# A change to a kernel

A Trainium2 kernel in Tile for eight cores. Each change is traced through the code before it is run; then its result is given, and at the end why.

## The inputs

From the reference program:

~~~python
D_MODEL = 2048
BATCH = 1
SEQ = 256
DEPTH = 1
MLA_HEADS = 8
Q_LORA = 512
KV_LORA = 512
QK_NOPE = 128
QK_ROPE = 64
V_DIM = 128
ROPE_THETA = 10000.0
Q_BLOCK = 128
DIL_HEADS = 8
DIL_DIM = 128
DIL_PATTERNS = ((128, 1), (512, 4), (2048, 16))
DIL_BLOCK = 64
N_BRANCH = 2
D_FF = -(-8 * D_MODEL // (3 * 256)) * 256
RMS_EPS = 1e-6
NEG_INF = -1e30
D_IN = Q_LORA + KV_LORA + QK_ROPE + 3 * DIL_HEADS * DIL_DIM + N_BRANCH * D_MODEL
kernel_name = "hybrid_mla_dilated_gated_encoder"
_drawn_inputs = setup_float32
def setup_float32(seed: int = 0) -> dict:
    key = jax.random.key(0)
    ks = jax.random.split(key, 22)
    def dense(k, fan_in, fan_out):
        return jax.random.normal(k, (DEPTH, fan_in, fan_out), jnp.float32) * fan_in ** -0.5
    def gain(k, n):
        return 1.0 + 0.05 * jax.random.normal(k, (DEPTH, n), jnp.float32)
    return {
        "x": jax.random.normal(ks[0], (BATCH, SEQ, D_MODEL), jnp.float32),
        "g_mix": gain(ks[1], D_MODEL),
        "w_in": dense(ks[2], D_MODEL, D_IN),
        "b_gate": 0.02 * jax.random.normal(ks[3], (DEPTH, N_BRANCH * D_MODEL), jnp.float32),
        "g_cq": gain(ks[4], Q_LORA),
        "w_uq": dense(ks[5], Q_LORA, MLA_HEADS * (QK_NOPE + QK_ROPE)),
        "g_ckv": gain(ks[6], KV_LORA),
        "w_ukv": dense(ks[7], KV_LORA, MLA_HEADS * (QK_NOPE + V_DIM)),
        "g_q_nope": gain(ks[8], QK_NOPE),
        "g_q_rope": gain(ks[9], QK_ROPE),
        "g_k_nope": gain(ks[10], QK_NOPE),
        "g_k_rope": gain(ks[11], QK_ROPE),
        "g_q_dil": gain(ks[12], DIL_DIM),
        "g_k_dil": gain(ks[13], DIL_DIM),
        "w_o_mla": dense(ks[14], MLA_HEADS * V_DIM, D_MODEL),
        "w_o_dil": dense(ks[15], DIL_HEADS * DIL_DIM, D_MODEL),
        "w_o": dense(ks[16], D_MODEL, D_MODEL),
        "g_ffn": gain(ks[17], D_MODEL),
        "w_gate_up": dense(ks[18], D_MODEL, 2 * D_FF),
        "w_down": dense(ks[19], D_FF, D_MODEL),
    }
def setup_float32(seed=0):
    import zlib
    import numpy as np
    out = dict(_drawn_inputs(seed))
    spreads = {}
    factors = {'g_mix': 3.71,
     'b_gate': 8.0,
     'g_cq': 8.0,
     'g_ckv': 8.0,
     'g_q_nope': 8.0,
     'g_q_rope': 8.0,
     'g_k_nope': 8.0,
     'g_k_rope': 8.0,
     'g_q_dil': 8.0,
     'g_k_dil': 8.0,
     'g_ffn': 7.393}
    for name, (base, spread) in spreads.items():
        noise = np.random.default_rng([zlib.crc32(name.encode()), seed]).standard_normal(out[name].shape)
        drawn = base * np.exp(spread * noise) if base else spread * noise
        out[name] = __import__('jax').numpy.asarray(drawn.astype(out[name].dtype))
    for name, factor in factors.items():
        out[name] = (out[name] * factor).astype(out[name].dtype)
    return out
def setup_inputs():
    return {k: jnp.asarray(v).astype(jnp.bfloat16) for k, v in setup_float32(0).items()}
~~~

## The kernel

This version passes the check below.

~~~python
import numpy as np
from concourse import mybir
import concourse.bass as bass
from concourse.libnrt import TRN2_NUM_CORES_PER_NODE
from concourse.replica_groups import get_cc_xor_peer_info
F32 = mybir.dt.float32
F16 = mybir.dt.float16
BF = mybir.dt.bfloat16
ACT = mybir.ActivationFunctionType
ALU = mybir.AluOpType
AX = mybir.AxisListType
EPS = 1e-6
CORES = ("core_a", "core_b", "hbm")
def input_shard_spec():
    col = (None, None, CORES)
    return {
        "w_uq": col,
        "w_ukv": col,
        "w_o_mla": col,
        "w_o_dil": col,
        "w_o": col,
        "w_down": col,
        "g_ffn": (None, CORES),
    }
def _consts():
    inv = (np.float32(10000.0) ** (-np.arange(0, 64, 2, dtype=np.float32) / np.float32(64))).astype(np.float32)
    ang = np.arange(256, dtype=np.float32)[:, None] * inv[None, :]
    cos, sin = np.cos(ang).astype(np.float32), np.sin(ang).astype(np.float32)
    rope = np.concatenate([cos, cos, -sin, sin], axis=1).reshape(2, 128, 128).transpose(1, 0, 2).reshape(128, 256).astype(np.float16)
    d = np.abs(np.arange(128)[:, None] - np.arange(384)[None, :] + 128)
    cnt = (d <= 64).astype(np.float64) + (d % 4 == 0) + (d % 16 == 0)
    bias = np.stack([
        np.where(cnt > 0, -(2.0 ** -(h + 1)) * d + np.log(np.maximum(cnt, 1)), -1e30) for h in range(8)
    ]).astype(np.float32)
    return np.eye(128, dtype=np.float16), np.ascontiguousarray(rope), np.ascontiguousarray(bias)
def kernel(tc, ins, outs):
    with tc.manual_schedule(engines={mybir.EngineType.PE, mybir.EngineType.SP, mybir.EngineType.Activation, mybir.EngineType.DVE, mybir.EngineType.Pool}):
        _kernel(tc, ins, outs)
def _kernel(tc, ins, outs):
    nc = tc.nc
    out = outs[0]
    id_np, rope_np, bias_np = _consts()
    id_d = nc.inline_tensor(id_np, name="id_tab")
    rope_d = nc.inline_tensor(rope_np, name="rope_tab")
    bias_d = nc.inline_tensor(bias_np, name="bias_tab")
    PE, V, A, G = nc.tensor, nc.vector, nc.scalar, nc.gpsimd
    with tc.sbuf_pool(name="sb", bufs=1) as sb, tc.psum_pool(name="ps", bufs=1) as pp:
        def ps(bank, shape, dt=F32):
            return pp.tile(shape, dt, name=f"ps{bank}", tag=f"b{bank}")
        SYNC = mybir.DependencyInfo(mybir.DependencyClass.Sync, mybir.DependencyReason.DATA)
        id16 = sb.tile([128, 128], F16, name="id16")
        xt = sb.tile([128, 2, 2048], BF, name="xt", tag="wo")
        xv = ins["x"][0].rearrange("(b p) c -> p b c", p=128)
        nc.sync.dma_start(out=xt[:, 0, :], in_=xv[:, 0, :])
        A.dma_start(out=id16[:], in_=id_d[:, :])
        A.dma_start(out=xt[:, 1, :], in_=xv[:, 1, :])
        vec = sb.tile([16, 128], BF, name="vec")
        vec2 = sb.tile([18, 128], BF, name="vec2")
        rows = lambda n: ins[n][0].rearrange("(a b) -> a b", b=128)
        A.dma_start(out=vec[:], in_=rows("g_mix"))
        pid = nc.sync.partition_id()
        par = V.partition_id() % 2
        own, other = par * 128, (1 - par) * 128
        G.dma_start(out=vec2[0:4, :], in_=rows("g_cq"))
        G.dma_start(out=vec2[4:8, :], in_=rows("g_ckv"))
        for i, n in enumerate(("g_q_dil", "g_k_dil", "g_q_nope", "g_k_nope")):
            G.dma_start(out=vec2[8 + i:9 + i, :], in_=rows(n))
        G.dma_start(out=vec2[12:14, :], in_=rows("g_ffn"))
        grow = sb.tile([1, 128], BF, name="grow")
        G.dma_start(out=grow[:, 0:64], in_=ins["g_q_rope"][0:1, :])
        G.dma_start(out=grow[:, 64:128], in_=ins["g_k_rope"][0:1, :])
        win = ins["w_in"][0].rearrange("(k p) c -> p k c", p=128)
        wc = sb.tile([128, 16, 128], BF, name="wc", tag="wc")
        reg = sb.tile([128, 15360], BF, name="reg")
        wqk = reg[:, 0:4096].rearrange("p (k c) -> p k c", k=8)
        wv = reg[:, 4096:6144].rearrange("p (k c) -> p k c", k=8)
        wg = reg[:, 7168:15360].rearrange("p (k s c) -> p k s c", k=16, s=2)
        wkr = sb.tile([128, 16, 8], BF, name="wkr")
        wuq = sb.tile([128, 4, 192], BF, name="wuq")
        wukv = sb.tile([128, 4, 256], BF, name="wukv")
        bias = sb.tile([128, 384], F32, name="bias")
        rope = sb.tile([128, 2, 128], F16, name="rope")
        wod = sb.tile([128, 8, 256], BF, name="wod")
        woa = sb.tile([128, 8, 256], BF, name="woa", tag="woa")
        xr = sb.tile([128, 2, 256], BF, name="xr")
        wgu0 = sb.tile([128, 16, 2, 320], BF, name="wgu0")
        wgu1 = reg[:, 0:12288].rearrange("p (k s c) -> p k s c", k=16, s=2)
        wdn = sb.tile([128, 8, 5, 256], BF, name="wdn")
        done = []
        W = 4
        def load(out, in_, after=None):
            d = nc.sync.dma_start(out=out, in_=in_)
            if len(done) >= W:
                tc.add_manual_dep(d.ins, done[-W].ins.name, SYNC, reason="queue depth")
            if after is not None:
                tc.add_manual_dep(d.ins, after.ins.name, SYNC, reason="queue order")
            done.append(d)
        def halves(n=2):
            return [slice(h * (16 // n), (h + 1) * (16 // n)) for h in range(n)]
        for ks in halves():
            load(wc[:, ks, :], win[:, ks, bass.ds(pid * 128, 128)])
        bg = ins["b_gate"][0].rearrange("(s c) -> s c", s=2)
        load(vec2[14:18, :], bg[:, bass.ds(pid * 256, 256)].rearrange("s (a b) -> s a b", b=128))
        def load_pair(dst, j, after=None):
            load(dst, win[:, bass.ds(pid % 2 * 8, 8), bass.ds(pid // 2 * 256 + (1088 + 1024 * j), 256)], after)
        def load_g(s, h, after=None):
            load(wg[:, halves()[h], s, :], win[:, halves()[h], bass.ds(pid * 256 + (4160 + 2048 * s), 256)], after)
        load_pair(wqk[:, :, 0:256], 0)
        load(wkr[:], win[:, :, bass.ds(pid * 8 + 1024, 8)])
        load_pair(wqk[:, :, 256:512], 1)
        load(wuq[:], ins["w_uq"][0].rearrange("(k p) c -> p k c", p=128))
        qkm = sb.tile([128, 4, 256], F16, name="qkm")
        epsc = sb.tile([128, 1], F32, name="epsc")
        ones = sb.tile([128, 128], F32, name="ones")
        onesb = sb.tile([128, 128], BF, name="onesb")
        warm = sb.tile([128, 512], BF, name="warm")
        V.memset(warm[:], 0.0)
        V.memset(epsc[:], EPS)
        V.memset(ones[:], 1.0)
        V.memset(onesb[:], 1.0)
        V.memset(qkm[:], 0.0)
        A.preload_act_table_set("natural_log_exp_and_others")
        idbf = sb.tile([128, 128], BF, name="idbf")
        call = sb.tile([128, 8, 128], F32, name="call")
        call16 = call[:].bitcast(F16)
        callb = call[:].bitcast(BF)
        cst = sb.tile([128, 8, 18], F32, name="cst")
        stall = sb.tile([128, 8, 2], F32, name="stall")
        oall = [sb.tile([128, 8, 256], BF, name=f"oall{i}") for i in range(2)]
        zall = [sb.tile([128, 8, 256], BF, name=f"zall{i}") for i in range(2)]
        h2 = sb.tile([128, 2, 8, 256], BF, name="h2")
        a5 = sb.tile([128, 8, 256], BF, name="a5")
        o2 = sb.tile([64, 8, 256], BF, name="o2")
        rqk = sb.tile([128, 2, 2, 128], F16, name="rqk")
        rv = sb.tile([128, 2, 128], F16, name="rv")
        h2all = [h2[:, i] for i in range(2)]
        aall = [oall[0][:], oall[1][:], zall[0][:], zall[1][:], callb, a5[0:64]]
        outall = [h2[:, i] for i in range(2)]
        stages = [call, cst, stall, *oall, *zall, h2, a5, o2, rqk, rv]
        with tc.collective(replica_groups=[list(range(8))], shared_outs=[d[:] for d in stages], sems=20) as cc:
            nsem = [0]
            def gather(dst, src):
                sem = cc.sems[nsem[0]]
                nsem[0] += 1
                inc = cc.remote_dma_broadcast_einops(dst, src, remote_sem=sem, repeat="R p f -> S p R f")
                cc.wait_inc(sem, inc, acquire=[dst])
            def swap(dst, src):
                sem = cc.sems[nsem[0]]
                nsem[0] += 1
                for arm in tc.SwitchCoreId([mybir.EngineType.Pool], n=TRN2_NUM_CORES_PER_NODE):
                    peer = get_cc_xor_peer_info(arm.logical, 1, node_id_4=arm.node_id_4)
                    cc.remote_dma(dst, src, remote_sem=sem, pid=peer.peer_pid, routing_id=peer.peer_routing_id, dma_engine_mask=peer.peer_dma_mask)
                cc.wait_inc(sem, 16, acquire=[dst])
            def keep_warm(bank, n):
                p = ps(bank, [128, 512])
                for _ in range(n):
                    PE.matmul(p[:], warm[:, 0:128], warm[:], start=True, stop=True)
            keep_warm(6, 10)
            hT = sb.tile([128, 16, 256], F16, name="hT")
            sx = sb.tile([128, 2, 2], F32, name="sx")
            rx = sb.tile([128, 2], F32, name="rx")
            dg = sb.tile([128, 2, 128], F16, name="dg")
            jka = sb.tile([128, 1024], BF, name="jka", tag="jka")
            jkv = sb.tile([128, 1152], BF, name="jkv", tag="jkv")
            def squares(tb, n):
                A.activation(jka[:, 0:n], xt[:, tb, 0:n], ACT.Square, accum_out=sx[:, tb, 0:1])
                V.scalar_tensor_tensor(jkv[:, 0:2048 - n], xt[:, tb, n:2048], 1.0, xt[:, tb, n:2048], ALU.mult, ALU.mult, accum_out=sx[:, tb, 1:2])
            def diag(tb):
                V.scalar_tensor_tensor(rx[:, tb:tb + 1], sx[:, tb, 0:1], 2048 * EPS, sx[:, tb, 1:2], ALU.add, ALU.add)
                A.activation(rx[:, tb:tb + 1], rx[:, tb:tb + 1], ACT.Ln, scale=1.0 / 2048)
                A.activation(rx[:, tb:tb + 1], rx[:, tb:tb + 1], ACT.Exp, scale=-0.5)
                A.mul(dg[:, tb, :], id16[:], rx[:, tb:tb + 1])
            def turn(tb, q, on_v):
                ts = slice(tb * 128, (tb + 1) * 128)
                p_x = ps(tb * 4 + q, [128, 4, 128])
                for j in range(4):
                    k = q * 4 + j
                    PE.matmul(p_x[:, j, :], xt[:, tb, k * 128:(k + 1) * 128], dg[:, tb, :], start=True, stop=True)
                if on_v:
                    V.tensor_tensor(hT[:, q * 4:q * 4 + 4, ts], p_x[:], gm[:, q * 4:q * 4 + 4].unsqueeze(2).broadcast_to([128, 4, 128]), ALU.mult)
                else:
                    for j in range(4):
                        k = q * 4 + j
                        A.mul(hT[:, k, ts], p_x[:, j, :], gm[:, k:k + 1])
            squares(0, 1024)
            diag(0)
            V.tensor_copy(idbf[:], id16[:])
            p_v = ps(7, [128, 16], BF)
            PE.transpose(p_v[:], vec[:], idbf[0:16, 0:16])
            gm = sb.tile([128, 16], F32, name="gm")
            squares(1, 960)
            V.tensor_copy(gm[:], p_v[:])
            diag(1)
            turn(0, 0, True)
            turn(0, 1, False)
            turn(0, 2, True)
            turn(0, 3, False)
            keep_warm(6, 4)
            turn(1, 0, True)
            turn(1, 1, False)
            turn(1, 2, True)
            turn(1, 3, True)
            def hsta(k, tb):
                return hT[:, k, tb * 128:(tb + 1) * 128]
            p_c = ps(0, [128, 256])
            arrive = [(0, 0), (0, 2), (0, 1), (1, 0), (1, 2), (0, 3), (1, 3), (1, 1)]
            for i, (tb, q) in enumerate(arrive):
                for k in range(4 * q, 4 * q + 4):
                    PE.matmul(p_c[:, tb * 128:(tb + 1) * 128], wc[:, k, :], hsta(k, tb), start=i == 0 and k == 4 * q, stop=i == 7 and k == 4 * q + 3)
            p_s = ps(1, [128, 18])
            p_v2 = ps(7, [128, 18], BF)
            PE.transpose(p_v2[:], vec2[:], idbf[0:18, 0:18])
            vT = sb.tile([128, 18], F32, name="vT")
            p_gr = ps(6, [128, 128])
            PE.matmul(p_gr[:], onesb[0:1, :], grow[:], start=True, stop=True)
            for tb in range(2):
                for k in range(16):
                    PE.matmul(p_s[:, 2 + 8 * tb:10 + 8 * tb], hsta(k, tb), wkr[:, k, :], start=k == 0, stop=k == 15)
            pay = sb.tile([128, 128], F32, name="pay")
            pay16 = pay[:].bitcast(F16)
            csq = sb.tile([128, 256], BF, name="csq")
            hown = sb.tile([128, 8, 256], F16, name="hown")
            V.tensor_copy(hown[:], hT[:, bass.ds(par * 8, 8), :])
            pay_i = V.tensor_copy(pay16, p_c[:])
            gather(call[:], pay[:])
            A.activation(csq[:], pay16, ACT.Square)
            for tb in range(2):
                PE.matmul(p_s[:, tb:tb + 1], csq[:, tb * 128:(tb + 1) * 128], onesb[:, 0:1], start=True, stop=True)
            pst = sb.tile([128, 18], F32, name="pst")
            pi = V.tensor_copy(pst[:], p_s[:])
            gather(cst[:], pst[:])
            load(wukv[:], ins["w_ukv"][0].rearrange("(k p) c -> p k c", p=128), pay_i)
            V.tensor_copy(vT[:], p_v2[:])
            gr = sb.tile([128, 2, 64], F32, name="gr")
            A.copy(gr[:], p_gr[:].rearrange("p (a b) -> p a b", a=2))
            hb = sb.tile([128, 4], F32, name="hb")
            V.tensor_scalar(hb[:], vT[:, 14:18], 0.5, None, ALU.mult)
            gg = sb.tile([128, 2], F32, name="gg")
            V.tensor_tensor(gg[:], vT[:, 8:12:2], vT[:, 9:12:2], ALU.mult)
            wuq16 = sb.tile([128, 4, 192], F16, name="wuq16")
            wukv16 = sb.tile([128, 4, 256], F16, name="wukv16")
            def fold(k):
                V.tensor_scalar(wuq16[:, k, 0:64], wuq[:, k, 128:192], vT[:, k:k + 1], None, ALU.mult)
                V.tensor_scalar(wuq16[:, k, 64:192], wuq[:, k, 0:128], vT[:, k:k + 1], None, ALU.mult)
                V.tensor_scalar(wukv16[:, k, :], wukv[:, k, :], vT[:, 4 + k:5 + k], None, ALU.mult)
            fold(0)
            p_qk = [ps(2 + tb, [128, 2, 256]) for tb in range(2)]
            p_vd = ps(0, [128, 2, 256])
            pqk = sb.tile([128, 2, 2, 128], F16, name="pqk")
            pv_ = sb.tile([128, 2, 128], F16, name="pv_")
            def mm_qk(j):
                for tb in range(2):
                    for k in range(8):
                        PE.matmul(p_qk[tb][:, j, :], hown[:, k, tb * 128:(tb + 1) * 128], wqk[:, k, j * 256:(j + 1) * 256], start=j == 0 and k == 0, stop=j == 1 and k == 7)
            mm_qk(0)
            for k in range(1, 4):
                fold(k)
            mm_qk(1)
            load(rope[:], rope_d[:, :].rearrange("p (b f) -> p b f", b=2), pay_i)
            load_pair(wv[:], 2, pi)
            load_g(0, 0)
            ropeg = sb.tile([128, 4, 128], F32, name="ropeg")
            for i in range(2):
                for lo, hi, g0 in ((0, 64, 0), (64, 96, 32), (96, 128, 0)):
                    G.tensor_tensor(ropeg[:, 2 * i:2 * i + 2, lo:hi], rope[:, :, lo:hi], gr[:, i:i + 1, g0:g0 + hi - lo].broadcast_to([128, 2, hi - lo]), ALU.mult)
            p_m = [ps(4 + tb, [128, 448]) for tb in range(2)]
            for tb in range(2):
                for k in range(4):
                    PE.matmul(p_m[tb][:, 0:192], call16[:, k, tb * 128:(tb + 1) * 128], wuq16[:, k, :], start=k == 0, stop=k == 3)
                for k in range(4):
                    PE.matmul(p_m[tb][:, 192:448], call16[:, 4 + k, tb * 128:(tb + 1) * 128], wukv16[:, k, :], start=k == 0, stop=k == 3)
            for tb in range(2):
                for k in range(8):
                    PE.matmul(p_vd[:, tb, :], hown[:, k, tb * 128:(tb + 1) * 128], wv[:, k, :], start=k == 0, stop=k == 7)
            ms = sb.tile([128, 10], F32, name="ms")
            rm = sb.tile([128, 10], F32, name="rm")
            rn = sb.tile([128, 4, 64], F32, name="rn")
            t1 = sb.tile([128, 4, 64], F32, name="ro1")
            t2 = sb.tile([128, 4, 64], F32, name="ro2")
            vm = sb.tile([128, 2, 128], BF, name="vm")
            sqr = sb.tile([128, 2, 64], F32, name="sqr")
            mc = sb.tile([128, 2, 2], F32, name="mc")
            sqm = sb.tile([128, 2, 320], F32, name="sqm", tag="jka")
            kr = cst[:, :, 2:18].rearrange("p r (b j) -> p b r j", b=2)
            def rope_mix(i):
                ii = slice(i, i + 2)
                V.tensor_tensor(t1[:, ii], rn[:, ii], ropeg[:, ii, 0:64], ALU.mult)
                V.tensor_tensor(t2[:, ii, 0:32], rn[:, ii, 32:64], ropeg[:, ii, 64:96], ALU.mult)
                V.tensor_tensor(t2[:, ii, 32:64], rn[:, ii, 0:32], ropeg[:, ii, 96:128], ALU.mult)
                V.tensor_tensor(qkm[:, ii, 128:192], t1[:, ii], t2[:, ii], ALU.add)
            for tb in range(2):
                A.activation(sqr[:, tb, :].rearrange("p (r j) -> p r j", r=8), kr[:, tb], ACT.Square, scale=64.0 ** -0.5)
            V.tensor_reduce(mc[:], cst[:, :, 0:2].rearrange("p (g r) b -> p g b r", g=2), AX.X, ALU.add)
            V.tensor_reduce(ms[:, 8:10], sqr[:], AX.X, ALU.add)
            A.activation(rm[:, 8:10], ms[:, 8:10], ACT.Ln, bias=epsc[:])
            A.activation(rm[:, 8:10], rm[:, 8:10], ACT.Exp, scale=-0.5)
            mc2 = sb.tile([128, 2, 2], F32, name="mc2")
            V.tensor_scalar(mc2[:], mc[:], 1.0 / 512, EPS, ALU.mult, ALU.add)
            eq = sb.tile([128, 2, 3], F32, name="eq")
            for i, g in enumerate((1, 0, 0)):
                V.tensor_scalar(eq[:, :, i], mc2[:, g, :], EPS, None, ALU.mult)
            V.tensor_copy(ms[:, 6:8], mc2[:, 1, :])
            def m_squares(tb):
                A.activation(sqm[:, tb, 64:320], p_m[tb][:, 64:320], ACT.Square, scale=128.0 ** -0.5)
                A.activation(sqm[:, tb, 0:64], p_m[tb][:, 0:64], ACT.Square, scale=64.0 ** -0.5)
            def m_sums(tb):
                V.tensor_reduce(ms[:, 3 * tb + 1:3 * tb + 3], sqm[:, tb, 64:320].rearrange("p (a b) -> p a b", a=2), AX.X, ALU.add)
                V.tensor_reduce(ms[:, 3 * tb:3 * tb + 1], sqm[:, tb, 0:64], AX.X, ALU.add)
            for tb in range(2):
                pqi = V.tensor_copy(pqk[:, tb], p_qk[tb][:, :, bass.ds(other, 128)])
            swap(rqk[:], pqk[:])
            load_g(0, 1, pqi)
            load(bias[:], bias_d[bass.ds(pid, 1), :, :].rearrange("o p f -> p (o f)"))
            load_g(1, 0)
            load_g(1, 1)
            load(wod[:], ins["w_o_dil"][0].rearrange("(k p) c -> p k c", p=128))
            load(woa[:], ins["w_o_mla"][0].rearrange("(k p) c -> p k c", p=128))
            gpid = G.partition_id()
            G.tensor_copy(xr[:], xt[:, :, bass.ds(gpid * 256, 256)])
            m_squares(0)
            for tb in range(2):
                V.tensor_scalar(rn[:, 2 + tb, :].rearrange("p (r j) -> p r j", r=8), kr[:, tb], rm[:, 8 + tb:9 + tb], None, ALU.mult)
            rope_mix(2)
            m_sums(0)
            m_squares(1)
            m_sums(1)
            msv = ms[:, 0:6].rearrange("p (b i) -> p b i", b=2)
            V.tensor_tensor(msv[:, :, 0:2], msv[:, :, 0:2], eq[:, :, 1:3], ALU.add)
            V.tensor_tensor(ms[:, 2:6:3], ms[:, 2:6:3], eq[:, :, 0], ALU.add)
            A.activation(rm[:, 0:8], ms[:, 0:8], ACT.Ln)
            A.activation(rm[:, 0:8], rm[:, 0:8], ACT.Exp, scale=-0.5)
            qkd = sb.tile([128, 2, 2, 128], F16, name="qkd")
            kd = sb.tile([128, 2, 128], F16, name="kd")
            vd = sb.tile([128, 2, 128], BF, name="vd")
            md = sb.tile([128, 2, 2], F32, name="md")
            rd = sb.tile([128, 2, 2], F32, name="rd")
            sqd = sb.tile([128, 2, 2, 128], F32, name="sqd", tag="wc")
            rqs = sb.tile([128, 2], F32, name="rqs")
            def d_stats(j):
                for tb in range(2):
                    A.activation(sqd[:, tb, j, :], qkd[:, tb, j, :], ACT.Square, scale=128.0 ** -0.5, accum_out=md[:, j, tb:tb + 1])
                A.activation(rd[:, j, :], md[:, j, :], ACT.Ln, bias=epsc[:])
                A.activation(rd[:, j, :], rd[:, j, :], ACT.Exp, scale=-0.5)
            for tb in range(2):
                V.tensor_tensor(qkd[:, tb], p_qk[tb][:, :, bass.ds(own, 128)], rqk[:, tb], ALU.add)
            d_stats(1)
            V.tensor_scalar(qkm[:, 0, 0:128], p_m[0][:, 64:192], rm[:, 1:2], None, ALU.mult)
            A.mul(qkm[:, 1, 0:128], p_m[1][:, 64:192], rm[:, 4:5])
            V.tensor_scalar(rn[:, 0, :], p_m[0][:, 0:64], rm[:, 0:1], None, ALU.mult)
            for tb in range(2):
                V.tensor_scalar(kd[:, tb, :], qkd[:, tb, 1, :], rd[:, 1, tb:tb + 1], None, ALU.mult)
            V.tensor_scalar(rn[:, 1, :], p_m[1][:, 0:64], rm[:, 3:4], None, ALU.mult)
            for tb in range(2):
                A.mul(qkm[:, 2 + tb, 0:128], p_m[tb][:, 192:320], rm[:, 2 + 3 * tb:3 + 3 * tb])
            V.tensor_copy(pv_[:], p_vd[:, :, bass.ds(other, 128)])
            swap(rv[:], pv_[:])
            vown = sb.tile([128, 2, 128], F16, name="vown")
            V.tensor_copy(vown[:], p_vd[:, :, bass.ds(own, 128)])
            G.tensor_tensor(vd[:], vown[:], rv[:], ALU.add)
            rope_mix(0)
            for tb in range(2):
                A.mul(vm[:, tb, :], p_m[tb][:, 320:448], rm[:, 6 + tb:7 + tb])
            d_stats(0)
            gt = sb.tile([128, 2, 2, 256], F32, name="gt")
            gorder = [(0, 0), (0, 1), (1, 0), (1, 1)]
            p_gt = {}
            def gate(i, lo, hi):
                s, ct = gorder[i]
                if lo == 0:
                    p_gt[i] = ps((1, 0, 2)[i], [128, 256])
                for k in range(lo, hi):
                    PE.matmul(p_gt[i][:], wg[:, k, s, ct * 128:(ct + 1) * 128], hT[:, k, :], start=k == 0, stop=k == 15)
            def gate_out(i, func):
                s, ct = gorder[i]
                A.activation(gt[:, s, ct, :], p_gt[i][:], func, scale=0.5, bias=hb[:, 2 * s + ct:2 * s + ct + 1])
            p_mt = [ps(7, [128, 2, 256], F16), ps(6, [128, 2, 256], F16)]
            def mtr(i, h):
                for tb in range(2):
                    PE.transpose(p_mt[h][:, i, tb * 128:(tb + 1) * 128], qkm[:, 2 * i + tb, h * 128:(h + 1) * 128], id16[:])
            mT = sb.tile([128, 2, 2, 256], F16, name="mT")
            prm = sb.tile([128, 2, 256], F16, name="prm")
            prd = sb.tile([128, 2, 256], F16, name="prd")
            td = sb.tile([128, 2, 256], F32, name="td", tag="jkv")
            sm = sb.tile([128, 4, 4], F32, name="sm")
            scm = 192.0 ** -0.5
            gate(0, 0, 10)
            p_dt = ps(2, [128, 2, 256], F16)
            for tb in range(2):
                PE.transpose(p_dt[:, 0, tb * 128:(tb + 1) * 128], qkd[:, tb, 0, :], id16[:])
            for tb in range(2):
                PE.transpose(p_dt[:, 1, tb * 128:(tb + 1) * 128], kd[:, tb, :], id16[:])
            dT = sb.tile([128, 2, 256], F16, name="dT")
            V.tensor_scalar(dT[:, 0, :], p_dt[:, 0, :], gg[:, 0:1], None, ALU.mult)
            V.tensor_copy(dT[:, 1, :], p_dt[:, 1, :])
            V.tensor_scalar(rqs[:], rd[:, 0, :], 128.0 ** -0.5, None, ALU.mult)
            gate(0, 10, 16)
            mtr(0, 0)
            mtr(1, 0)
            gate(1, 0, 4)
            mtr(0, 1)
            mtr(1, 1)
            p_sd = ps(3, [128, 2, 256])
            for qb in range(2):
                PE.matmul(p_sd[:, qb, :], dT[:, 0, qb * 128:(qb + 1) * 128], dT[:, 1, :], start=True, stop=True)
            A.mul(mT[:, 0, 0, :], p_mt[0][:, 0, :], gg[:, 1:2])
            A.copy(mT[:, 0, 1, :], p_mt[0][:, 1, :])
            V.tensor_copy(mT[:, 1, :, :], p_mt[1][:])
            for qb in range(2):
                V.scalar_tensor_tensor(td[:, qb, :], p_sd[:, qb, :], rqs[:, qb:qb + 1], bias[:, 128 - 128 * qb:384 - 128 * qb], ALU.mult, ALU.add)
                V.tensor_reduce(sm[:, 1, 2 + qb:3 + qb], td[:, qb, :], AX.X, ALU.max, negate=True)
                A.activation(prd[:, qb, :], td[:, qb, :], ACT.Exp, bias=sm[:, 1, 2 + qb:3 + qb], accum_out=sm[:, 2, 2 + qb:3 + qb])
            gate(1, 4, 8)
            p_ms = [ps(4 + qb, [128, 256]) for qb in range(2)]
            for qb in range(2):
                for h in range(2):
                    PE.matmul(p_ms[qb][:], mT[:, h, 0, qb * 128:(qb + 1) * 128], mT[:, h, 1, :], start=h == 0, stop=h == 1)
            def m_softmax(qb):
                V.tensor_reduce(sm[:, 0, qb:qb + 1], p_ms[qb][:], AX.X, ALU.max)
                V.tensor_scalar(sm[:, 1, qb:qb + 1], sm[:, 0, qb:qb + 1], -scm, None, ALU.mult)
                A.activation(prm[:, qb, :], p_ms[qb][:], ACT.Exp, bias=sm[:, 1, qb:qb + 1], scale=scm, accum_out=sm[:, 2, qb:qb + 1])
            m_softmax(0)
            V.reciprocal(sm[:, 3, 2:4], sm[:, 2, 2:4])
            for qb in range(2):
                V.tensor_scalar(prd[:, qb, :], prd[:, qb, :], sm[:, 3, 2 + qb:3 + qb], None, ALU.mult)
            m_softmax(1)
            def ptr(pr, banks, name, eng):
                pT = sb.tile([128, 2, 256], F16, name=f"pT_{name}")
                for kb in range(2):
                    p_pt = ps(banks[kb], [128, 256], F16)
                    for qb in range(2):
                        PE.transpose(p_pt[:, qb * 128:(qb + 1) * 128], pr[:, qb, kb * 128:(kb + 1) * 128], id16[:])
                    if eng == "a":
                        A.copy(pT[:, kb, :], p_pt[:])
                    else:
                        V.tensor_copy(pT[:, kb, :], p_pt[:])
                return pT
            def pv(pT, v, bank, dst, eng):
                p_o = ps(bank, [128, 256])
                for kb in range(2):
                    PE.matmul(p_o[:], v[:, kb, :], pT[:, kb, :], start=kb == 0, stop=kb == 1)
                return A.copy(dst, p_o[:]) if eng == "a" else V.tensor_copy(dst, p_o[:])
            oa = sb.tile([128, 256], BF, name="oa")
            ob = sb.tile([128, 256], BF, name="ob")
            gate(1, 8, 16)
            gate(2, 0, 8)
            pTd = ptr(prd, (3, 7), "d", "v")
            gate(2, 8, 11)
            obi = pv(pTd, vd, 6, ob[:], "a")
            gather(oall[1][:], ob[:])
            V.reciprocal(sm[:, 3, 0:2], sm[:, 2, 0:2])
            for qb in range(2):
                V.tensor_scalar(prm[:, qb, :], prm[:, qb, :], sm[:, 3, qb:qb + 1], None, ALU.mult)
            A.preload_act_table_set("exp_and_others")
            gate(2, 11, 13)
            pTm = ptr(prm, (4, 5), "m", "v")
            gate(2, 13, 16)
            oai = pv(pTm, vm, 7, oa[:], "v")
            gather(oall[0][:], oa[:])
            gate_out(0, ACT.Tanh)
            gate_out(1, ACT.Tanh)
            gate_out(2, ACT.Tanh)
            p_xr = ps(3, [128, 2, 256], BF)
            for ct in range(2):
                for tb in range(2):
                    PE.transpose(p_xr[:, ct, tb * 128:(tb + 1) * 128], xr[:, tb, ct * 128:(ct + 1) * 128], idbf[:])
            xT = sb.tile([128, 2, 256], F32, name="xT")
            A.copy(xT[:], p_xr[:])
            wo = sb.tile([128, 16, 256], BF, name="wo", tag="wo")
            wo_d = ins["w_o"][0].rearrange("(k p) c -> p k c", p=128)
            for ks in halves():
                load(wo[:, ks, :], wo_d[:, ks, :])
            wgu_d = ins["w_gate_up"][0].rearrange("(k p) c -> p k c", p=128)
            CH = [slice(4 * c, 4 * c + 4) for c in range(4)]
            def load_gu0(c, s, after):
                load(wgu0[:, CH[c], s, :], wgu_d[:, CH[c], bass.ds(pid * 704 + 5632 * s, 320)], after)
            def load_gu1(c, after):
                for s in range(2):
                    load(wgu1[:, CH[c], s, :], wgu_d[:, CH[c], bass.ds(pid * 704 + (320 + 5632 * s), 384)], after)
            T = [slice(0, 128), slice(128, 256)]
            xTg = sb.tile([128, 2, 256], F32, name="xTg")
            gfh = sb.tile([128, 2], F32, name="gfh")
            V.tensor_scalar(gfh[:], vT[:, 12:14], 0.5, None, ALU.mult)
            for ct in range(2):
                V.tensor_scalar(xTg[:, ct, :], xT[:, ct, :], vT[:, 12 + ct:13 + ct], None, ALU.mult)
            zi = {}
            def gate3(tb):
                p = ps((5, 1)[tb], [128, 256])
                for k in range(16):
                    PE.matmul(p[:, T[tb]], wg[:, k, 1, 128:256], hT[:, k, T[tb]], start=k == 0, stop=k == 15)
                A.activation(gt[:, 1, 1, T[tb]], p[:, T[tb]], ACT.Tanh, scale=0.5, bias=hb[:, 3:4])
            def y_z(tb):
                p = ps(6 + tb, [128, 2, 128])
                for ct in range(2):
                    for h in range(8):
                        PE.matmul(p[:, ct, :], wod[:, h, ct * 128:(ct + 1) * 128], oall[1][:, h, T[tb]], start=h == 0, stop=h == 7)
                zb = sb.tile([128, 2, 128], F32, name=f"zb{tb}", tag="tmp", bufs=6)
                V.scalar_tensor_tensor(zb[:], gt[:, 1, :, T[tb]], 1.0, p[:], ALU.add, ALU.mult)
                za = sb.tile([128, 2, 128], F32, name=f"za{tb}", tag="tmp", bufs=6)
                z = sb.tile([128, 2, 128], BF, name=f"z{tb}")
                for ct in range(2):
                    p = ps(((4, 3), (0, 5))[tb][ct], [128, 128])
                    for h in range(8):
                        PE.matmul(p[:], woa[:, h, ct * 128:(ct + 1) * 128], oall[0][:, h, T[tb]], start=h == 0, stop=h == 7)
                    V.scalar_tensor_tensor(za[:, ct, :], gt[:, 0, ct, T[tb]], 1.0, p[:], ALU.add, ALU.mult)
                    zi[tb] = V.tensor_tensor(z[:, ct, :], za[:, ct, :], zb[:, ct, :], ALU.add)
                gather(zall[tb][:], z[:].rearrange("p c t -> p (c t)"))
            wdn2 = sb.tile([128, 4, 256], BF, name="wdn2", tag="wc")
            FF = [0, 128, 320, 448, 576]
            wdn_d = ins["w_down"][0].rearrange("(r f) c -> f r c", r=8)
            def load_dn(i, parts, after=None):
                for r in parts:
                    load(wdn[:, r, i, :], wdn_d[FF[i]:FF[i] + 128, r], after)
            load_gu0(0, 0, oai)
            load_gu0(0, 1, oai)
            for e in range(2):
                load(wdn2[64 * e:64 * e + 64], wdn_d[256:320, e::2], oai)
            gate3(0)
            y_z(0)
            load_gu0(1, 0, zi[0])
            load_dn(0, (slice(0, 4),), zi[0])
            gate3(1)
            y_z(1)
            x1 = sb.tile([128, 2, 256], F32, name="x1")
            x1q = sb.tile([128, 2, 256], BF, name="x1q", tag="jkv")
            p_st = ps(1, [128, 2])
            p_w = {}
            hgi = {}
            def w_o(tb):
                hg = sb.tile([128, 2, 128], BF, name=f"hg{tb}")
                for ct in range(2):
                    p = p_w[tb, ct] = ps(((2, 4), (3, 0))[tb][ct], [128, 128])
                    for k in range(16):
                        PE.matmul(p[:], wo[:, k, ct * 128:(ct + 1) * 128], zall[tb][:, k // 2, T[k % 2]], start=k == 0, stop=k == 15)
                    hgi[tb] = V.scalar_tensor_tensor(hg[:, ct, :], p[:], gfh[:, ct:ct + 1], xTg[:, ct, T[tb]], ALU.mult, ALU.add)
                gather(h2all[tb], hg[:].rearrange("p c t -> p (c t)"))
            w_o(0)
            load_gu0(1, 1, zi[1])
            load_gu0(2, 0, hgi[0])
            w_o(1)
            load_gu0(2, 1, hgi[1])
            for g in range(2):
                load_gu0(3, g, hgi[1])
            for tb in range(2):
                for ct in range(2):
                    V.scalar_tensor_tensor(x1[:, ct, T[tb]], p_w[tb, ct][:], 0.5, xT[:, ct, T[tb]], ALU.mult, ALU.add)
                A.activation(x1q[:, :, T[tb]], x1[:, :, T[tb]], ACT.Square)
            st = sb.tile([128, 2], F32, name="st")
            def stats():
                for tb in range(2):
                    for ct in range(2):
                        PE.matmul(p_st[:, tb:tb + 1], x1q[:, ct, T[tb]], onesb[:, 0:1], start=ct == 0, stop=ct == 1)
                sti = V.tensor_copy(st[:], p_st[:])
                gather(stall[:], st[:])
                for c in range(4):
                    load_gu1(c, sti)
            def gu_mm(p, w, c, tb=None):
                for k in range(4 * c, 4 * c + 4):
                    if tb is None:
                        PE.matmul(p[:].rearrange("p (b t) -> p b t", b=2), w(k), h2[:, :, k // 2, T[k % 2]], start=k == 0, stop=k == 15)
                    else:
                        PE.matmul(p[:, T[tb]], w(k), h2[:, tb, k // 2, T[k % 2]], start=k == 0 and tb == 0, stop=False)
            def w0(i, s):
                return lambda k: wgu0[:, k, s, i * 128:(i + 1) * 128]
            def w1(i, s):
                return lambda k: wgu1[:, k, s, i * 128:(i + 1) * 128]
            pt = [ps(b, [128, 256]) for b in (5, 6, 7, 4)]
            def first(c, tb=None):
                for j in (0, 2, 1, 3):
                    gu_mm(pt[j], w0(j // 2, j % 2), c, tb)
            first(0, 0)
            first(1, 0)
            stats()
            first(0, 1)
            first(1, 1)
            first(2)
            first(3)
            ss = sb.tile([128, 2], F32, name="ss")
            V.tensor_reduce(ss[:], stall[:].rearrange("p r b -> p b r"), AX.X, ALU.add)
            ss2 = sb.tile([128, 2], F32, name="ss2")
            V.tensor_scalar(ss2[:], ss[:], 1.0 / 2048, EPS, ALU.mult, ALU.add)
            rs = sb.tile([128, 2], F32, name="rs")
            seed = sb.tile([128, 2], mybir.dt.int32, name="seed")
            y2 = sb.tile([128, 2], F32, name="y2")
            V.tensor_scalar(seed[:], ss2[:].bitcast(mybir.dt.int32), 1, None, ALU.arith_shift_right)
            V.tensor_scalar(rs[:].bitcast(mybir.dt.int32), seed[:], -1, 0x5F3759DF, ALU.mult, ALU.add)
            for _ in range(4):
                V.tensor_tensor(y2[:], rs[:], rs[:], ALU.mult)
                V.scalar_tensor_tensor(y2[:], ss2[:], -0.5, y2[:], ALU.mult, ALU.mult)
                V.scalar_tensor_tensor(rs[:], y2[:], 1.5, rs[:], ALU.add, ALU.mult)
            rb = sb.tile([128, 2, 2, 128], BF, name="rb")
            for tb in range(2):
                V.tensor_scalar(rb[:, 0, tb, :], ones[:], rs[:, tb:tb + 1], None, ALU.mult)
                V.scalar_tensor_tensor(rb[:, 1, tb, :], ones[:], rs[:, tb:tb + 1], rb[:, 0, tb, :], ALU.mult, ALU.subtract)
            wgu5 = sb.tile([128, 16, 128], BF, name="wgu5", tag="woa")
            for h in range(4):
                for s in range(2):
                    G.tensor_copy(wgu5[:, h * 4:(h + 1) * 4, s * 64:(s + 1) * 64], wgu0[:, h * 4:(h + 1) * 4, s, 256:320])
            for i in range(5):
                load_dn(i, (slice(4, 8),) if i == 0 else (slice(0, 8),))
            def act_piece(i, gp, up, n):
                vv = sb.tile([128, 256], F32, name=f"vv{i}", tag="tmp", bufs=6)
                th = sb.tile([128, 256], F32, name=f"th{i}", tag="tmp", bufs=6)
                uu = sb.tile([128, 256], F32, name=f"uu{i}", tag="tmp", bufs=6)
                ac = sb.tile([n, 256], BF, name=f"ac{i}")
                V.tensor_tensor(vv[0:n, :], gp, R[0:n, :], ALU.mult)
                A.activation(th[0:n, :], vv[0:n, :], ACT.Tanh, scale=0.5)
                V.tensor_tensor(uu[0:n, :], up, R[0:n, :] if n == 128 else R[64:128, :], ALU.mult)
                V.scalar_tensor_tensor(th[0:n, :], th[0:n, :], 1.0, vv[0:n, :], ALU.add, ALU.mult)
                V.tensor_tensor(ac[:], th[0:n, :], uu[0:n, :], ALU.mult)
                gather(aall[i], ac[:])
            pm = ps(3, [128, 256])
            for c in range(4):
                gu_mm(pm, lambda k: wgu5[:, k, :], c)
                if c == 2:
                    p_R = ps(1, [128, 256])
                    for tb in range(2):
                        for j in range(2):
                            PE.matmul(p_R[:, tb * 128:(tb + 1) * 128], rb[:, j, tb, :], idbf[:], start=j == 0, stop=j == 1)
                    R = sb.tile([128, 256], F32, name="R")
                    A.copy(R[:], p_R[:])
            for i in range(2):
                act_piece(i, pt[2 * i][:], pt[2 * i + 1][:], 128)
            act_piece(5, pm[0:64, :], pm[64:128, :], 64)
            pt = [ps(b, [128, 256]) for b in (0, 1, 2, 5, 6, 4)]
            for c in range(4):
                for j in range(6):
                    gu_mm(pt[j], w1(j // 2, j % 2), c)
            for i in range(3):
                act_piece(2 + i, pt[2 * i][:], pt[2 * i + 1][:], 128)
            G.tensor_copy(a5[64:128, 0::2, :], a5[0:64, 1::2, :])
            SEG = [(0, 128), (128, 64), (192, 64)]
            DB = [(7, 3), (0, 1), (2, 5)]
            p_d = {}
            def down(g, pieces):
                t0, n = SEG[g]
                for i in pieces:
                    w, a = (wdn[:, :, i, :], aall[i]) if i < 5 else (wdn2[:], a5[:, 0::2, :])
                    for ct in range(2):
                        if i == 0:
                            p_d[g, ct] = ps(DB[g][ct], [128, n])
                        last = 4 if i == 5 else 8
                        for r in range(last):
                            PE.matmul(p_d[g, ct][:], w[:, r, ct * 128:(ct + 1) * 128], a[:, r, t0:t0 + n], start=i == 0 and r == 0, stop=i == 4 and r == 7)
            foT = {}
            def add_x(g):
                t0, n = SEG[g]
                foT[g] = sb.tile([128, 2, n], BF, name=f"foT{g}")
                for ct in range(2):
                    V.scalar_tensor_tensor(foT[g][:, ct, :], p_d[g, ct][:], 0.5, x1[:, ct, t0:t0 + n], ALU.mult, ALU.add)
            def emit(g, dst):
                t0, n = SEG[g]
                p = ps((6, 4, 6)[g], [n, 256], BF)
                for ct in range(2):
                    PE.transpose(p[:, ct * 128:(ct + 1) * 128], foT[g][:, ct, :], idbf[:])
                fo = sb.tile([n, 256], BF, name=f"fo{g}")
                f = V.tensor_copy(fo[:], p[:])
                gather(dst, fo[:])
                return f
            def store(eng, g, src, lo, hi, after=None):
                t0 = SEG[g][0]
                d = eng.dma_start(out=out[0, t0 + lo:t0 + hi, :], in_=src[lo:hi].rearrange("p r f -> p (r f)"))
                if after is not None:
                    tc.add_manual_dep(d.ins, after.ins.name, SYNC, reason="queue order")
            for g in range(3):
                down(g, (0, 1))
            down(0, (5, 2, 3, 4))
            add_x(0)
            down(1, (5, 2))
            emit(0, h2[:, 0])
            store(nc.sync, 0, h2[:, 0], 0, 64)
            down(1, (3, 4))
            add_x(1)
            down(2, (5, 2))
            emit(1, h2[0:64, 1])
            down(2, (3, 4))
            add_x(2)
            last = emit(2, o2[:])
            store(nc.sync, 0, h2[:, 0], 64, 128, last)
            store(A, 1, h2[0:64, 1], 0, 64, last)
            store(nc.sync, 2, o2[:], 0, 32)
            store(A, 2, o2[:], 32, 64)
~~~

## The check

Each version is built for the chip and then run in the instruction-level simulator with its race detector on. The run must end, and the outputs must be finite and agree with the reference within bounds. A version can fail by a data race, a semaphore race, a deadlock, NaN or inf, wrong values, a read of memory that it has not written, or a refusal by the build. The simulator fills memory that was never written with NaN and refuses most reads of bytes that still belong to an earlier tile. Tile gives a tile its slot at its first write; tiles of one tag take their slots in the order in which the code first writes them, while other ready work may be reordered; a deadlock over slots is found when the kernel is built.

## Change 1, to the kernel above

~~~diff
--- before.py
+++ after.py
@@ -242,7 +242,6 @@
             def fold(k):
                 V.tensor_scalar(wuq16[:, k, 0:64], wuq[:, k, 128:192], vT[:, k:k + 1], None, ALU.mult)
                 V.tensor_scalar(wuq16[:, k, 64:192], wuq[:, k, 0:128], vT[:, k:k + 1], None, ALU.mult)
-                V.tensor_scalar(wukv16[:, k, :], wukv[:, k, :], vT[:, 4 + k:5 + k], None, ALU.mult)
             fold(0)
             p_qk = [ps(2 + tb, [128, 2, 256]) for tb in range(2)]
             p_vd = ps(0, [128, 2, 256])
@@ -255,6 +254,23 @@
             mm_qk(0)
             for k in range(1, 4):
                 fold(k)
+            ms = sb.tile([128, 10], F32, name="ms")
+            rm = sb.tile([128, 10], F32, name="rm")
+            sqr = sb.tile([128, 2, 64], F32, name="sqr")
+            mc = sb.tile([128, 2, 2], F32, name="mc")
+            mc2 = sb.tile([128, 2, 2], F32, name="mc2")
+            kr = cst[:, :, 2:18].rearrange("p r (b j) -> p b r j", b=2)
+            for tb in range(2):
+                A.activation(sqr[:, tb, :].rearrange("p (r j) -> p r j", r=8), kr[:, tb], ACT.Square, scale=64.0 ** -0.5)
+            V.tensor_reduce(mc[:], cst[:, :, 0:2].rearrange("p (g r) b -> p g b r", g=2), AX.X, ALU.add)
+            V.tensor_reduce(ms[:, 8:10], sqr[:], AX.X, ALU.add)
+            A.activation(rm[:, 8:10], ms[:, 8:10], ACT.Ln, bias=epsc[:])
+            A.activation(rm[:, 8:10], rm[:, 8:10], ACT.Exp, scale=-0.5)
+            V.tensor_scalar(mc2[:], mc[:], 1.0 / 512, EPS, ALU.mult, ALU.add)
+            for k in range(4):
+                V.tensor_scalar(wukv16[:, k, :], wukv[:, k, :], vT[:, 4 + k:5 + k], None, ALU.mult)
+            for tb in range(2):
+                pqi = V.tensor_copy(pqk[:, tb], p_qk[tb][:, :, bass.ds(other, 128)])
             mm_qk(1)
             load(rope[:], rope_d[:, :].rearrange("p (b f) -> p b f", b=2), pay_i)
             load_pair(wv[:], 2, pi)
@@ -272,30 +288,17 @@
             for tb in range(2):
                 for k in range(8):
                     PE.matmul(p_vd[:, tb, :], hown[:, k, tb * 128:(tb + 1) * 128], wv[:, k, :], start=k == 0, stop=k == 7)
-            ms = sb.tile([128, 10], F32, name="ms")
-            rm = sb.tile([128, 10], F32, name="rm")
             rn = sb.tile([128, 4, 64], F32, name="rn")
             t1 = sb.tile([128, 4, 64], F32, name="ro1")
             t2 = sb.tile([128, 4, 64], F32, name="ro2")
             vm = sb.tile([128, 2, 128], BF, name="vm")
-            sqr = sb.tile([128, 2, 64], F32, name="sqr")
-            mc = sb.tile([128, 2, 2], F32, name="mc")
             sqm = sb.tile([128, 2, 320], F32, name="sqm", tag="jka")
-            kr = cst[:, :, 2:18].rearrange("p r (b j) -> p b r j", b=2)
             def rope_mix(i):
                 ii = slice(i, i + 2)
                 V.tensor_tensor(t1[:, ii], rn[:, ii], ropeg[:, ii, 0:64], ALU.mult)
                 V.tensor_tensor(t2[:, ii, 0:32], rn[:, ii, 32:64], ropeg[:, ii, 64:96], ALU.mult)
                 V.tensor_tensor(t2[:, ii, 32:64], rn[:, ii, 0:32], ropeg[:, ii, 96:128], ALU.mult)
                 V.tensor_tensor(qkm[:, ii, 128:192], t1[:, ii], t2[:, ii], ALU.add)
-            for tb in range(2):
-                A.activation(sqr[:, tb, :].rearrange("p (r j) -> p r j", r=8), kr[:, tb], ACT.Square, scale=64.0 ** -0.5)
-            V.tensor_reduce(mc[:], cst[:, :, 0:2].rearrange("p (g r) b -> p g b r", g=2), AX.X, ALU.add)
-            V.tensor_reduce(ms[:, 8:10], sqr[:], AX.X, ALU.add)
-            A.activation(rm[:, 8:10], ms[:, 8:10], ACT.Ln, bias=epsc[:])
-            A.activation(rm[:, 8:10], rm[:, 8:10], ACT.Exp, scale=-0.5)
-            mc2 = sb.tile([128, 2, 2], F32, name="mc2")
-            V.tensor_scalar(mc2[:], mc[:], 1.0 / 512, EPS, ALU.mult, ALU.add)
             eq = sb.tile([128, 2, 3], F32, name="eq")
             for i, g in enumerate((1, 0, 0)):
                 V.tensor_scalar(eq[:, :, i], mc2[:, g, :], EPS, None, ALU.mult)
@@ -306,8 +309,6 @@
             def m_sums(tb):
                 V.tensor_reduce(ms[:, 3 * tb + 1:3 * tb + 3], sqm[:, tb, 64:320].rearrange("p (a b) -> p a b", a=2), AX.X, ALU.add)
                 V.tensor_reduce(ms[:, 3 * tb:3 * tb + 1], sqm[:, tb, 0:64], AX.X, ALU.add)
-            for tb in range(2):
-                pqi = V.tensor_copy(pqk[:, tb], p_qk[tb][:, :, bass.ds(other, 128)])
             swap(rqk[:], pqk[:])
             load_g(0, 1, pqi)
             load(bias[:], bias_d[bass.ds(pid, 1), :, :].rearrange("o p f -> p (o f)"))
@@ -323,12 +324,6 @@
             rope_mix(2)
             m_sums(0)
             m_squares(1)
-            m_sums(1)
-            msv = ms[:, 0:6].rearrange("p (b i) -> p b i", b=2)
-            V.tensor_tensor(msv[:, :, 0:2], msv[:, :, 0:2], eq[:, :, 1:3], ALU.add)
-            V.tensor_tensor(ms[:, 2:6:3], ms[:, 2:6:3], eq[:, :, 0], ALU.add)
-            A.activation(rm[:, 0:8], ms[:, 0:8], ACT.Ln)
-            A.activation(rm[:, 0:8], rm[:, 0:8], ACT.Exp, scale=-0.5)
             qkd = sb.tile([128, 2, 2, 128], F16, name="qkd")
             kd = sb.tile([128, 2, 128], F16, name="kd")
             vd = sb.tile([128, 2, 128], BF, name="vd")
@@ -344,6 +339,12 @@
             for tb in range(2):
                 V.tensor_tensor(qkd[:, tb], p_qk[tb][:, :, bass.ds(own, 128)], rqk[:, tb], ALU.add)
             d_stats(1)
+            m_sums(1)
+            msv = ms[:, 0:6].rearrange("p (b i) -> p b i", b=2)
+            V.tensor_tensor(msv[:, :, 0:2], msv[:, :, 0:2], eq[:, :, 1:3], ALU.add)
+            V.tensor_tensor(ms[:, 2:6:3], ms[:, 2:6:3], eq[:, :, 0], ALU.add)
+            A.activation(rm[:, 0:8], ms[:, 0:8], ACT.Ln)
+            A.activation(rm[:, 0:8], rm[:, 0:8], ACT.Exp, scale=-0.5)
             V.tensor_scalar(qkm[:, 0, 0:128], p_m[0][:, 64:192], rm[:, 1:2], None, ALU.mult)
             A.mul(qkm[:, 1, 0:128], p_m[1][:, 64:192], rm[:, 4:5])
             V.tensor_scalar(rn[:, 0, :], p_m[0][:, 0:64], rm[:, 0:1], None, ALU.mult)
@@ -383,7 +384,7 @@
             td = sb.tile([128, 2, 256], F32, name="td", tag="jkv")
             sm = sb.tile([128, 4, 4], F32, name="sm")
             scm = 192.0 ** -0.5
-            gate(0, 0, 10)
+            gate(0, 0, 4)
             p_dt = ps(2, [128, 2, 256], F16)
             for tb in range(2):
                 PE.transpose(p_dt[:, 0, tb * 128:(tb + 1) * 128], qkd[:, tb, 0, :], id16[:])
@@ -393,10 +394,9 @@
             V.tensor_scalar(dT[:, 0, :], p_dt[:, 0, :], gg[:, 0:1], None, ALU.mult)
             V.tensor_copy(dT[:, 1, :], p_dt[:, 1, :])
             V.tensor_scalar(rqs[:], rd[:, 0, :], 128.0 ** -0.5, None, ALU.mult)
-            gate(0, 10, 16)
+            gate(0, 4, 16)
             mtr(0, 0)
             mtr(1, 0)
-            gate(1, 0, 4)
             mtr(0, 1)
             mtr(1, 1)
             p_sd = ps(3, [128, 2, 256])
@@ -409,7 +409,7 @@
                 V.scalar_tensor_tensor(td[:, qb, :], p_sd[:, qb, :], rqs[:, qb:qb + 1], bias[:, 128 - 128 * qb:384 - 128 * qb], ALU.mult, ALU.add)
                 V.tensor_reduce(sm[:, 1, 2 + qb:3 + qb], td[:, qb, :], AX.X, ALU.max, negate=True)
                 A.activation(prd[:, qb, :], td[:, qb, :], ACT.Exp, bias=sm[:, 1, 2 + qb:3 + qb], accum_out=sm[:, 2, 2 + qb:3 + qb])
-            gate(1, 4, 8)
+            gate(1, 0, 8)
             p_ms = [ps(4 + qb, [128, 256]) for qb in range(2)]
             for qb in range(2):
                 for h in range(2):
@@ -467,8 +467,6 @@
             A.copy(xT[:], p_xr[:])
             wo = sb.tile([128, 16, 256], BF, name="wo", tag="wo")
             wo_d = ins["w_o"][0].rearrange("(k p) c -> p k c", p=128)
-            for ks in halves():
-                load(wo[:, ks, :], wo_d[:, ks, :])
             wgu_d = ins["w_gate_up"][0].rearrange("(k p) c -> p k c", p=128)
             CH = [slice(4 * c, 4 * c + 4) for c in range(4)]
             def load_gu0(c, s, after):
@@ -510,14 +508,15 @@
             def load_dn(i, parts, after=None):
                 for r in parts:
                     load(wdn[:, r, i, :], wdn_d[FF[i]:FF[i] + 128, r], after)
+            load(wo[:, 0:8, :], wo_d[:, 0:8, :])
+            for e in range(2):
+                load(wdn2[64 * e:64 * e + 64], wdn_d[256:320, e::2], obi)
+            load(wo[:, 8:16, :], wo_d[:, 8:16, :], oai)
             load_gu0(0, 0, oai)
-            load_gu0(0, 1, oai)
-            for e in range(2):
-                load(wdn2[64 * e:64 * e + 64], wdn_d[256:320, e::2], oai)
             gate3(0)
             y_z(0)
+            load_gu0(0, 1, zi[0])
             load_gu0(1, 0, zi[0])
-            load_dn(0, (slice(0, 4),), zi[0])
             gate3(1)
             y_z(1)
             x1 = sb.tile([128, 2, 256], F32, name="x1")
@@ -596,7 +595,7 @@
                 for s in range(2):
                     G.tensor_copy(wgu5[:, h * 4:(h + 1) * 4, s * 64:(s + 1) * 64], wgu0[:, h * 4:(h + 1) * 4, s, 256:320])
             for i in range(5):
-                load_dn(i, (slice(4, 8),) if i == 0 else (slice(0, 8),))
+                load_dn(i, (slice(0, 8),))
             def act_piece(i, gp, up, n):
                 vv = sb.tile([128, 256], F32, name=f"vv{i}", tag="tmp", bufs=6)
                 th = sb.tile([128, 256], F32, name=f"th{i}", tag="tmp", bufs=6)
~~~

### Trace

1. The hunks in order.
 - `fold` loses its `wukv16` line, so only `wuq16` is written inside it.
 - Between the `fold(1..3)` loop and `mm_qk(1)` come the tiles `ms`, `rm`, `sqr`, `mc`, `mc2`, the view `kr`, the statistics on `cst`, the four `wukv16` scalings, and the two copies `pqk[:, tb]` from `p_qk[tb]` (banks 2 and 3).
 - The same lines leave their old places; `swap(rqk[:], pqk[:])` stays put.
 - `m_sums(1)`, the `msv` additions and the `rm[:, 0:8]` activations move behind `d_stats(1)`.
 - `gate(0, …)` splits 4/12 instead of 10/6; `gate(1, 0, 4)` and `gate(1, 4, 8)` merge into `gate(1, 0, 8)` (banks 1 and 0).
 - The `wo` loads move behind the definition of `load_dn`, mixed with `wdn2` (tag `wc`); `load_gu0(0, 1)` moves behind `y_z(0)`; `load_dn(0)` becomes a single load of all eight ranks.

2. The `wukv16` scaling. Does `wukv` hold data, and is `wukv16` complete before its reader? `load(wukv[:], …, pay_i)` is traced earlier, and `vT` is written by `V.tensor_copy(vT[:], p_v2[:])` earlier still. The loop runs k = 0, 1, 2, 3 and writes 256 columns each; the reader `PE.matmul(p_m[tb][:, 192:448], …, wukv16[:, k, :], …)` is traced later. This closes on those lines.

3. The statistics on `cst`. Could they be reading before the gather lands? `gather(cst[:], pst[:])` includes `cc.wait_inc(sem, inc, acquire=[dst])` and stands above `fold(0)`. `sqr`, `ms[:, 8:10]`, `mc` and `mc2` are each written before use under the same names, and `eq` still reads `mc2` afterwards. VectorE now waits for the peers' `pst` before it reaches the `pqk` copies. Each peer's `pst` needs `csq`, `p_s` and its own `wkr`, none of which depends on the local `mm_qk(1)`, so no cycle appears here.

4. The `pqk` copies. Who wrote the bytes they read?
 - The statement is `V.tensor_copy(pqk[:, tb], p_qk[tb][:, :, bass.ds(other, 128)])`. The tile is `[128, 2, 256]` F32, which is 2 × 256 × 4 = 2048 bytes, one full bank. The middle index is a full slice, so j = 0 and j = 1 are both read.
 - For `other` = 128 the copy takes columns 128–255 of j = 0 and columns 384–511 of the bank for j = 1. For `other` = 0 it takes 0–127 and 256–383.
 - Writers: `mm_qk(j)` writes `p_qk[tb][:, j, :]` only. `mm_qk(0)` at k = 0..7 writes columns 0–255, starting with `start=True` at j = 0, k = 0. Columns 256–511 are written only by `mm_qk(1)`.

5. Is `mm_qk(1)` before the copy? In the changed text the order is `mm_qk(0)`, the `fold` loop, the statistics, the scalings, the copies, then `mm_qk(1)`. Before the change the copies came well after `mm_qk(1)`. Dependencies are taken from accesses traced so far, so the copy waits for `mm_qk(0)`; the later matmuls become writers that must wait for the copy. No line makes the copy wait for the j = 1 matmuls. `kernel` also wraps everything in `tc.manual_schedule` over the five engines, and nothing visible there would put the later matmuls first.

6. What lies in columns 256–511 at that moment? The former tiles of tags `b2` and `b3` come from `turn(0, 2, True)` and `turn(0, 3, False)`, with `p_x = ps(tb * 4 + q, [128, 4, 128])` filling all 512 columns. `p_qk[0]` and `p_qk[1]` took those slots at `mm_qk(0)`'s first write. The right half is therefore never written under the new tile and still carries the earlier `p_x` data. The Trainium skill's PSUM page says that a `first_mm` matmul clears the has-written bits of the whole 2 KiB bank on the quadrants written, but not the data; the first matmul's start therefore leaves the right half with clear bits and old bytes. The copy reads exactly such bytes.

7. Could the open accumulation group be harmless? The j = 0 half has finished its eight additions, even though `stop` comes only at j = 1, k = 7. The same page allows a synchronised read of a partial sum in the middle of a group. So on hardware the left half is sound; the j = 1 half is at fault. It holds the k projection's share for the peer, later swapped into `rqk[:, :, 1]` and added into `qkd`.

8. Would this instead be a race? The copy and the later matmul touch the same bank, but the matmul is traced as a write after that read and is ordered behind it. The fault is one of content, certain on every core and for both tb.

9. The `m_sums(1)` move. `d_stats(1)` uses `md`, `rd` and `qkd`, all separate from `ms` and `rm`. `msv` is written before `rm[:, 0:8]`, and the first reader, `V.tensor_scalar(qkm[:, 0, 0:128], …, rm[:, 1:2], …)`, follows. Nothing is read early.

10. The gates. `gate(0, 0, 4)` then `gate(0, 4, 16)` covers k = 0..15 once. `gate(1, 0, 8)` then `gate(1, 8, 16)` does the same, with `p_gt[1]` allocated at lo = 0. Its bank 0 held `p_vd`, whose readers `pv_` and `vown` are traced earlier.

11. The loads. `wo` halves 0:8 and 8:16 cover 16 rows before `w_o(0)`; the slot's former tile `xt` has its last reader, `xr`, earlier. `obi` and `oai` exist by then, and `zi[0]` is set in `y_z(0)` before `load_gu0(0, 1, zi[0])`. `load_dn(0)` now writes `wdn[:, 0:8, 0, :]` once, before `down`. The depth edges point at `done[-W]`, always earlier. None of these forms a cycle.

12. Weighing: the only fault found is the `pqk` copy that reads the j = 1 halves of banks 2 and 3 before `mm_qk(1)` writes them. It is met on every schedule, ahead of any value comparison. The forecast is a refused read of bytes not written under this tile and still belonging to an earlier one.

Verdict before the run: it reads memory that it has not written, or goes out of bounds (chance of passing: 2 in 100).

### Result

The version read memory that it had not written, or went out of bounds.

~~~text
concourse.bass_interp.WorkerFailure: Worker process crashed during simulation: 1 (exit code 1), 2 (exit code 1), 3 (exit code 1), 4 (exit code 1), 5 (exit code 1), 6 (exit code 1), 7 (exit code 1), 8 (exit code 1)
Worker 1 raised RuntimeError: Attempt to read data for psum tensor ps2_363 (id: 16) accessed memory that's potentially conflicting with
- ps2_219 (line 49, id: 5)
(The other workers' errors are in this exception's `raised`, and on stderr.)
~~~

## Why change 1 failed

Another version passed the same check. Against the failing version:

~~~diff
--- before.py
+++ after.py
@@ -252,6 +252,7 @@
                     for k in range(8):
                         PE.matmul(p_qk[tb][:, j, :], hown[:, k, tb * 128:(tb + 1) * 128], wqk[:, k, j * 256:(j + 1) * 256], start=j == 0 and k == 0, stop=j == 1 and k == 7)
             mm_qk(0)
+            mm_qk(1)
             for k in range(1, 4):
                 fold(k)
             ms = sb.tile([128, 10], F32, name="ms")
@@ -271,7 +272,6 @@
                 V.tensor_scalar(wukv16[:, k, :], wukv[:, k, :], vT[:, 4 + k:5 + k], None, ALU.mult)
             for tb in range(2):
                 pqi = V.tensor_copy(pqk[:, tb], p_qk[tb][:, :, bass.ds(other, 128)])
-            mm_qk(1)
             load(rope[:], rope_d[:, :].rearrange("p (b f) -> p b f", b=2), pay_i)
             load_pair(wv[:], 2, pi)
             load_g(0, 0)
~~~

The fault is one of program order. `pqi = V.tensor_copy(pqk[:, tb], p_qk[tb][:, :, bass.ds(other, 128)])` takes 128 columns from each of the two j halves of `p_qk[tb]`, but when it is traced only `mm_qk(0)` has written, filling `p_qk[tb][:, 0, :]`. `mm_qk(1)`, the sole writer of the second 256 columns, comes after it. So no dependency makes the copy wait for that half; the later matmuls wait for the copy instead.

In bank 2 those columns were last filled by `turn(0, 2, True)`, whose `p_x` covers 4 × 128 = 512 columns. That tile is the `ps2_219` of the message and `p_qk[0]` is `ps2_363`: the calls of `ps`, counted from 1 in program order, give them 5 and 16, which are the ids printed. Bank 3 has the same fault through `turn(0, 3, False)`; the message does not name it.

The deciding rule is the check's, confirmed by the message: bytes not yet written under the new tile belong to the earlier one.

The added `mm_qk(1)` and the removal of the late call put both halves before the copies. That is a cure. A chip would compute wrong values too (not run): the Trainium skill's PSUM page says that `first_mm` clears has-written bits, not data. The stale transposes would be swapped into `rqk` as the peer's k share and added into `qkd`.

The trace in hindsight. The forecast was right. Steps 4 to 6 decided it: the full middle slice, the copy traced ahead of `mm_qk(1)`, and the 512-column `p_x` left in banks 2 and 3. Recounted, 2 × 256 × 4 = 2048 bytes, and the ranges 128–255 with 384–511, or 0–127 with 256–383, hold.

One detail of step 2 is false: `V.tensor_copy(vT[:], p_v2[:])` stands one line after `load(wukv[:], …, pay_i)`, not earlier still; both precede the scaling, so its conclusion holds. The "now" of step 3 marks nothing new, since the old text also put the `mc` reduction ahead of the `pqk` copies on VectorE. The result settles step 8's doubt: a refused read, not a race. Step 11's load reordering and step 9's moved `m_sums(1)` also stand in the passing version, so they break nothing in that check. The trace named no second fault.

To carry over. When a copy out of PSUM moves earlier, list every matmul call that fills the slice it reads, and check that each is traced before it, since a full slice over a tile filled in parts picks up the previous tile's bytes.
